# A change to a kernel

A Trainium2 kernel in Tile. Each change is traced through the code before it is run; then its result is given, and at the end why.

## The inputs

From the reference program:

~~~python
D_MODEL = 1024
BATCH = 1
SEQ = 256
DEPTH = 2
GRID_W = 64
CTX_LEN = 256
N_MIXERS = 2
N_ATT_LAYERS = (DEPTH + 1) // 2
N_MLSTM_LAYERS = DEPTH // 2
ATT_HEADS = 8
ATT_KV_HEADS = 2
ATT_GROUP = ATT_HEADS // ATT_KV_HEADS
ATT_HEAD_DIM = D_MODEL // ATT_HEADS
ROPE_PAIRS_PER_AXIS = ATT_HEAD_DIM // 4
ROPE_THETA = 10000.0
Q_BLOCK = 128
MLSTM_HEADS = 4
MLSTM_V_DIM = D_MODEL // MLSTM_HEADS
MLSTM_QK_DIM = MLSTM_V_DIM // 2
MLSTM_CONV_W = 3
MLSTM_CHUNK = 64
D_FF = 2816
N_MOD = 9
DEEPNORM_ALPHA = (2.0 * DEPTH) ** 0.25
DEEPNORM_BETA = (8.0 * DEPTH) ** -0.25
LN_EPS = 1e-5
RMS_EPS = 1e-6
DEPTH_2 = 1
N_HEADS = 8
HEAD_DIM = 64
V_DIM = 2 * HEAD_DIM
QK_WIDTH = N_HEADS * 2 * HEAD_DIM
ATTN_WIDTH = N_HEADS * V_DIM
SUBLN_EPS = 1e-5
LRU_WIDTH = D_MODEL
LRU_BLOCKS = 16
LRU_BLOCK_W = LRU_WIDTH // LRU_BLOCKS
CONV_WIDTH = 4
LRU_C = 8.0
N_GROUPS = 4
EXPERTS_PER_GROUP = 8
N_EXPERTS = N_GROUPS * EXPERTS_PER_GROUP
TOP_K_INNER = 2
EXPERT_FF = 512
ROUTER_BIAS_SCALE = 0.01
def setup_inputs(seed=0):
    out = dict(first_inputs(seed))
    for name, value in second_inputs(seed + 1).items():
        if name != "x":
            out[name + "_2"] = value
    return out
def setup_inputs(seed=0):
    import zlib
    import numpy as np
    out = dict(_drawn_inputs(seed))
    spreads = {}
    factors = {'att_q_gain': 8.0,
     'att_k_gain': 8.0,
     'ml_conv_b': 8.0,
     'ml_norm_g': 8.0,
     'lam_q1_2': 8.0,
     'b_rg_2': 26.897,
     'b_ig_2': 5.445,
     'b_rt_group_2': 15.097,
     'b_rt_expert_2': 9.683,
     'g_ple_2': 6.895}
    for name, (base, spread) in spreads.items():
        noise = np.random.default_rng([zlib.crc32(name.encode()), seed]).standard_normal(out[name].shape)
        drawn = base * np.exp(spread * noise) if base else spread * noise
        out[name] = __import__('jax').numpy.asarray(drawn.astype(out[name].dtype))
    for name, factor in factors.items():
        out[name] = (out[name] * factor).astype(out[name].dtype)
    return out
~~~

## The kernel

This version passes the check below. Parts that the changes do not touch are left out, as marked.

~~~python
import math
from contextlib import ExitStack
import numpy as np
import concourse.bass as bass
import concourse.tile as tile
from concourse import mybir
FP = mybir.dt.float32
FR = mybir.dt.float32r
AF = mybir.ActivationFunctionType
OP = mybir.AluOpType
AX = mybir.AxisListType
D = 1024
NF = 22
ALPHA = 4.0 ** 0.25
LN_EPS = 1e-5
RMS_EPS = 1e-6
PARTS = ((0, 8), (8, 7), (15, 7))
# ... lines 18 to 32 stand in the diff
CC = {}
NCC = {}
for _g, _l in (("con", (("ident", 128), ("onesD", 128), ("trif", 128), ("trib", 128))),
               ("rope", (("cos", 256), ("sin", 256))),
               ("con2", (("cmask", 512), ("prio", 8), ("before", 128), ("iota", 64)))):
    _n = 0
    for _name, _w in _l:
# ... lines 40 to 42 left out
class Act:
# ... lines 44 to 46 left out
    def tile(s, i):
        if s.t[i] is None:
            s.t[i] = s.k.slot(s.dt, name=s.name)
        return s.t[i]
    def __call__(s, c, lo=0, hi=None):
        o = (c % s.per) * s.nt
        return s.tile(c // s.per)[:, o + lo:o + (s.nt if hi is None else hi)]
class Split:
    def __init__(s, k, nt, name):
        s.h, s.l = Act(k, nt, FR, name + "h"), Act(k, nt, FR, name + "l")
class Kern:
    def __init__(s, tc, es, a):
        s.tc, s.nc, s.a, s.es = tc, tc.nc, a, es
        s.cst = s.pool(es, "cst", 1)
        s.ps = es.enter_context(tc.tile_pool(name="ps", bufs=8, space=bass.MemoryType.PSUM))
        nc = s.nc
        s.pc = s.cst.tile([128, NPC], FP, name="pc")
        nc.scalar.dma_start(s.pc, a["pc"])
        s.con = {}
        s.load_con("con", s.cst)
        s.ident = s.C("ident")
        s.onesD = s.C("onesD")
# ... lines 69 to 75 stand in the diff
    def load_con(s, g, pool):
        s.con[g] = pool.tile([128, NCC[g]], FP, name=g)
        s.nc.scalar.dma_start(s.con[g], s.a[g])
    def P(s, n):
        return s.pc[:, PC[n][0]:PC[n][1]]
    def pool(s, es, name, bufs, **k):
        return es.enter_context(s.tc.tile_pool(name=name, bufs=bufs, **k))
    def const(s, v):
        if v not in s.eps:
            t = s.cst.tile([128, 1], FP, name=f"k{len(s.eps)}")
            s.nc.gpsimd.memset(t, v)
            s.eps[v] = t
        return s.eps[v]
    def slot(s, dt=FP, n=1024, name="sl"):
        return s.pa.tile([128, 1040], dt, tag="a", name=name)[:, :n]
    def small(s, dt=FP, n=512, name="sm"):
        return s.pb.tile([128, 512], dt, tag="b", name=name)[:, :n]
    def bank(s, name="pb"):
        return s.ps.tile([128, 512], FP, tag="mm", name=name)
    def streams(s, es, units, raw=3, hl=5):
        s.wr = s.pool(es, "wr", raw)
        s.wh = s.pool(es, "wh", hl)
        s.stream, s.pos, s.ready = units, 0, []
    def _issue(s):
        nc = s.nc
        src, n, kind = s.stream[len(s.ready)]
        r = s.slot(n=n, name="araw") if kind == "r" else s.wr.tile([128, 1024], FP, tag="r", name="wraw")[:, :n]
        rv = r.rearrange("p (k c) -> p k c", k=src.shape[1]) if len(src.shape) == 3 else r
        s.tc.keep_in_program_order(nc.sync.dma_start(rv, src))
        if kind == "r":
            s.ready.append(r)
            return
        h = s.wh.tile([128, 1024], FR, tag="h", name="whi")[:, :n]
        l = s.wh.tile([128, 1024], FR, tag="l", name="wlo")[:, :n]
        nc.scalar.copy(h, r)
        nc.vector.tensor_sub(l, r, h.bitcast(FP))
        s.ready.append((h, l))
    def unit(s, w=None):
        while len(s.ready) < min(s.pos + 1 + s.LA, len(s.stream)):
# ... lines 115 to 127 left out
    def split(s, src, h, l):
        s.nc.scalar.copy(h, src)
        s.nc.vector.tensor_sub(l, src, h.bitcast(FP))
    def tproj(s, p, x, K, lo=0, hi=None, u=None):
        h, l = u or s.unit(128)
        for k in range(K):
            ins = s.mm3(p, (h[:, k], l[:, k]), x.h(k, lo, hi), x.l(k, lo, hi), k == 0, k == K - 1)
        return ins
# ... lines 136 to 161 left out
    def ada_steps(s, L, parts):
        nc = s.nc
        n = sum(w for _, w in parts) // 4
        st = {"i": 0}
# ... lines 166 to 176 left out
        def fin():
# ... lines 178 to 183 left out
            for pi, (c0, w) in enumerate(parts):
                gn = w // n
                ch = c0 // 128
                src = pt[:, :n].rearrange("p (t g x) -> p g t x", t=nt, g=4)[:, pi * gn:(pi + 1) * gn, :, 0:2]
# ... lines 188 to 198 left out
        for _ in range(n):
# ... lines 200 to 206 left out
    def coef(s, L, i, shift, scale, name):
# ... lines 208 to 210 left out
        bc = lambda ap: ap.unsqueeze(2).broadcast_to((128, 8, 2))
# ... lines 212 to 232 left out
    def stats(s, z, d):
# ... lines 234 to 241 left out
        sq = s.small(n=256, name="sq")
# ... lines 243 to 246 left out
    def ln_stats(s, z, eps=LN_EPS / ALPHA ** 2):
        nc = s.nc
        V = nc.vector
        mr = s.small(name="mr")
        nc.scalar.activation(mr[:, 0:1], s.SQ[z][:, 511:512], AF.Sqrt)
        pm = s.bank("pm")
        nc.tensor.matmul(pm, s.onesD, s.SQ[z], start=True, stop=True)
# ... lines 254 to 259 left out
        nc.scalar.activation(rs, rs, AF.Sqrt, bias=s.const(eps))
        V.reciprocal(rs, rs)
        return mean, rs
    def ln_apply(s, z, st, co, xo, slack=True, ds=range(8)):
# ... lines 264 to 284 left out
    def outs(s, x, K, nt, gate, last, ln, lo=0, fill=0):
# ... lines 286 to 299 left out
        def half(z, d):
            p = s.bank("py")[:, :256]
            ins = s.tproj(p, x, K, z * 256, z * 256 + 256, us[d - nb])
# ... lines 303 to 313 left out
        ins = half(1, nb)
# ... lines 315 to 322 left out
    def ffn(s, L, f, nt, skew, ln, lo=0, fill=0):
# ... lines 324 to 326 left out
        gate = None
        for part, (k0, kn) in enumerate(PARTS):
# ... lines 329 to 352 left out
            while j < kn:
                pa, pu = s.bank("pa")[:, :nt], s.bank("pu")[:, :nt]
# ... lines 355 to 360 left out
            if part == 0:
                gate = s.gatec(L, 2 + 6 * f, 0.5 / ALPHA, f"gc{L}{f}")
# ... lines 363 to 377 left out
    def load(s, dst, src):
        s.tc.keep_in_program_order(s.nc.sync.dma_start(dst, src))
    def attn(s, gate, ln):
        nc = s.nc
        V, A, G = nc.vector, nc.scalar, nc.gpsimd
# ... lines 383 to 398 left out
        def norms(ps, H):
            ss = s.st.tile([128, 4, 4], FP, tag="ss", name="ss")[:, :len(ps), :H]
            for j, p in enumerate(ps):
                sq = s.small(n=H * 128, name="sq")
# ... lines 403 to 407 left out
        def rope(p, rs, H, t, i, dst):
# ... lines 409 to 411 left out
            bc = lambda ap: ap.unsqueeze(1).broadcast_to((128, H, 128))
# ... lines 413 to 457 left out
        qT, es, pts = {}, {}, {}
        def queries(hd):
            qT[hd] = transposed(lambda t: qn[hd // 4][t // 2][:, t % 2, hd % 4])
        def scores(hd):
            kh, kl = kT[hd // 4]
            qh, ql = qT.pop(hd)
            mx = s.st.tile([128, 2, 4], FP, tag="mx", name="mx")
            ps = [s.bank("psc") for _ in range(3)]
# ... lines 466 to 511 left out
        for _ in q0:
# ... lines 513 to 535 left out
    def gates(s):
        nc = s.nc
        V, A = nc.vector, nc.scalar
# ... lines 539 to 542 left out
        gi, gf, t1, t2 = g36("gi"), g36("gf"), g36("t1"), g36("t2")
# ... lines 544 to 550 left out
        A.activation(t1, t1, AF.Exp, scale=-1.0)
        A.activation(t1, t1, AF.Ln, bias=1.0)
# ... lines 553 to 558 left out
        M = gi
        V.tensor_tensor(F, F, M, OP.add)
        A.activation(F, F, AF.Exp, scale=-1.0)
# ... lines 562 to 567 left out
        for dst, src in ((mrow, M), (Er, F)):
# ... lines 569 to 578 left out
    def mlstm(s, gate, ln):
        nc = s.nc
        V, A, G = nc.vector, nc.scalar, nc.gpsimd
        x = s.x
        cw = s.P("ml_conv_w").rearrange("p (j c) -> p j c", j=3)
        cb = s.P("ml_conv_b")
        def qk(c, nt, h, l):
            p = s.bank("pqk")[:, :nt]
            s.tproj(p, x, 8, 0, nt)
            xs = s.slot(n=1032, name="cx")
# ... lines 589 to 626 left out
        st = {}
        def weights(hd, dr):
            sb, mb = st[hd]
            r = dr * 32 + hd
            M = mb[:, dr * 256:(dr + 1) * 256]
            el = s.small(name="el").rearrange("p (c q) -> p c q", c=2)
            ec = s.small(name="ec").rearrange("p (c q) -> p c q", c=2)
            fc, ft = (0, 1) if dr == 0 else (1, 0)
            for c in range(2):
                A.activation(ec[:, c], M, AF.Exp, scale=-1.0, bias=acol[:, 2 + c, r:r + 1])
            for c in range(2):
                cc = slice(c * 128, c * 128 + 128)
                V.scalar_tensor_tensor(el[:, c, cc], M[:, cc], acol[:, c, r:r + 1], tri[dr], OP.subtract, OP.max)
                A.activation(el[:, c, cc], el[:, c, cc], AF.Exp, scale=-1.0)
            ff = slice(ft * 128, ft * 128 + 128)
            A.activation(el[:, fc, ff], M[:, ff], AF.Exp, scale=-1.0, bias=acol[:, fc, r:r + 1])
            whc = s.small(FR, name="whc")
            wlc = s.small(FR, name="wlc")
            whl = s.small(FR, name="whl")
            wll = s.small(FR, name="wll")
            ecf, elf = ec.rearrange("p c q -> p (c q)"), el.rearrange("p c q -> p (c q)")
            V.scalar_tensor_tensor(ecf, sb[1], sc, ecf, OP.mult, OP.mult)
            s.split(ecf, whc, wlc)
            for q0, q1 in (((0, 256), (384, 512)) if dr == 0 else ((0, 128), (256, 512))):
                V.scalar_tensor_tensor(elf[:, q0:q1], sb[0][:, q0:q1], sc, elf[:, q0:q1], OP.mult, OP.mult)
                s.split(elf[:, q0:q1], whl[:, q0:q1], wll[:, q0:q1])
            st[hd, dr] = whc, wlc, whl, wll
# ... lines 654 to 711 left out
        og = [s.slot(name="og") for _ in range(2)]
# ... lines 713 to 733 left out
        next(go)
        next(go)
        for hd in range(4):
            if hd:
                weights(hd, 1)
            values(hd, 0)
            for _ in range(2):
                next(go, None)
            if hd < 3:
                if hd:
                    scores(hd + 1)
                weights(hd + 1, 0)
            values(hd, 1)
            for _ in range(2):
                next(go, None)
# ... lines 749 to 752 left out
        s.outs(o, 8, 256, gate, True, ln)
    @staticmethod
    def mix_units(a):
        T = lambda c: (a["w2_t"][c], 1024, "w")
        out = [T(c) for c in range(16, 32)]
        out += [T(0), T(8)]
        out += [(a["w2_v"][b, kp], 1024, "w") for b in range(2) for kp in range(4)]
        for hd in range(8):
            if hd < 7:
                out += [T(hd + 1), T(9 + hd)]
            out += [T(32 + hd), T(40 + hd)]
        out += [(a["w_lru"][d], 1024, "w") for d in range(8)] + [(a["w_attn"][d], 1024, "w") for d in range(8)]
        return out + [(a["w_out2"][b, kp], 1024, "w") for b in range(2) for kp in range(4)]
    def mix_coef(s, g, b):
        G = s.nc.gpsimd
        c = s.cst.tile([128, 2, 8], FP, name="cmix")
        G.tensor_tensor(c[:, 0], g, s.P("g_mix"), OP.mult)
        G.tensor_tensor(c[:, 1], b, s.P("g_mix"), OP.mult)
        s.cmix = g, b, c[:, 0], c[:, 1]
    def mix_norm(s, st):
# ... lines 773 to 776 left out
        for d in range(8):
            n = s.h[0](d)
            if st:
                e = nc.gpsimd if d > 5 else nc.vector
                e.tensor_tensor(n, n, st[0], OP.subtract)
                e.tensor_tensor(n, n, st[1], OP.mult)
            sq = s.small(n=256, name="sq")
            nc.scalar.activation(sq, n, AF.Square, scale=g[:, d:d + 1], bias=b[:, d:d + 1])
            nc.tensor.matmul(pq, s.onesD, sq, start=(d == 0), stop=(d == 7))
        rs = s.small(n=256, name="rs2")
        nc.scalar.activation(rs, pq, AF.Sqrt, bias=s.const(RMS_EPS))
        nc.vector.reciprocal(rs, rs)
        s.x = Split(s, 256, "x")
        for d in range(8):
            nc.scalar.activation(xg(d), s.h[0](d), AF.Identity, scale=g2[:, d:d + 1], bias=b2[:, d:d + 1])
            nc.vector.tensor_mul(xg(d), xg(d), rs)
# ... lines 793 to 799 stand in the diff
        x = s.x
        def tp():
            p = s.bank("pz")[:, :256]
            s.tproj(p, x, 8)
            return p
        F = lambda n: Act(s, 256, FP, n)
        t8 = s.small(n=64, name="t8")
        sp, e1, e2, e3, sp4, sp8 = (t8[:, 8 * i:8 * i + 8] for i in range(6))
        lam = s.P("lam")
        A.activation(e1, lam, AF.Abs)
        A.activation(e1, e1, AF.Exp, scale=-1.0)
        V.tensor_scalar_add(e2, e1, 2.0)
        V.reciprocal(e2, e2)
# ... lines 813 to 820 left out
        V.scalar_tensor_tensor(sp, e3, 2.0, sp, OP.mult, OP.add)
        V.tensor_scalar_mul(sp4, sp, 4.0)
        V.tensor_scalar_mul(sp8, sp, -8.0)
        lv = s.small(name="lv")
        lj = lv[:, 256:320]
        lv = lv[:, :256].rearrange("p (i d) -> p i d", i=4)
        s.load(lv, a["lam4"].partition_broadcast(128))
        lm = s.st.tile([128, 4], FP, tag="lm", name="lm")
        for i in range(2):
            V.scalar_tensor_tensor(lj, lv[:, 2 * i], 1.0, lv[:, 2 * i + 1], OP.mult, OP.mult, accum_out=lm[:, i:i + 1])
        A.activation(lm[:, 0:2], lm[:, 0:2], AF.Exp)
# ... lines 832 to 834 left out
        V.tensor_scalar_mul(gsub, s.P("g_subln"), 0.8)
        bd = [s.slot(name="bd").rearrange("p (c w) -> p c w", c=8) for _ in range(2)]
        for i in range(2):
            s.load(bd[i], a["w_gates"][:, i])
        xc, rg, ig, av, gg = F("xc"), F("rg"), F("ig"), F("av"), F("gg")
        hg = Split(s, 256, "hg")
        cw = s.P("w_conv").rearrange("p (j c) -> p j c", j=4)
        cb, br, bi = s.P("b_conv"), s.P("b_rg"), s.P("b_ig")
        for c in range(8):
            p = tp()
            xp = s.small(n=259, name="cx")
            G.memset(xp[:, 0:3], 0.0)
            A.copy(xp[:, 3:], p)
            y = xc(c)
            A.activation(y, p, AF.Identity, bias=cb[:, c:c + 1], scale=cw[:, 3, c:c + 1])
            for j in range(3):
                V.scalar_tensor_tensor(y, xp[:, j:j + 256], cw[:, j, c:c + 1], y, OP.mult, OP.add)
        for c in range(8):
            A.activation(gg(c), tp(), AF.Gelu_apprx_tanh)
        for c in range(8):
# ... lines 855 to 857 left out
            A.activation(rg(c), p[:, :256], AF.Sigmoid, bias=br[:, c:c + 1])
            A.activation(ig(c), p[:, 256:], AF.Sigmoid, bias=bi[:, c:c + 1])
        def lru():
            for c in range(8):
                A.activation(av(c), rg(c), AF.Exp, scale=sp8[:, c:c + 1])
                A.activation(rg(c), rg(c), AF.Tanh, scale=sp4[:, c:c + 1])
                if c % 4 == 3:
                    G.tensor_tensor(ig.tile(c // 4), ig.tile(c // 4), xc.tile(c // 4), OP.mult)
# ... lines 866 to 891 left out
        def scores(hd):
# ... lines 893 to 902 left out
            for t in range(2):
# ... lines 904 to 907 left out
                mx = s.st.tile([128, 2, 2], FP, tag="mx2", name="mx2")
# ... lines 909 to 927 left out
        def values(hd):
# ... lines 929 to 934 left out
            sq = s.small(n=256, name="osq")
            A.activation(sq, po, AF.Square)
            return sq
        def square_sums(hd, sq):
            ss = s.bank("pss")[:, :2]
            for t in range(2):
                nc.tensor.matmul(ss[:, t:t + 1], sq[:, t * 128:(t + 1) * 128], s.const(1.0 / 128), start=True, stop=True)
            V.tensor_copy(ssq[:, 2 * hd:2 * hd + 2], ss)
        def gates(hd):
# ... lines 944 to 946 left out
            if hd % 2 == 0:
                sab[hd // 2] = s.slot(name="sab").rearrange("p (i h t) -> p i h t", h=2, i=2)
            A.copy(sab[hd // 2][:, :, hd % 2], p.rearrange("p (i t) -> p i t", i=2))
        rec = lru()
        queries(0)
        vh = [s.slot(FR, name="vh2") for _ in range(2)]
        vl = [s.slot(FR, name="vl2") for _ in range(2)]
        for b in range(2):
            banks = [(t, s.bank("pv")) for t in range(2)]
            s.nproj(banks, x)
            for t, p in banks:
                s.split(p, vh[t][:, b * 512:(b + 1) * 512], vl[t][:, b * 512:(b + 1) * 512])
            next(rec)
        pthl = []
        for i in range(2):
            sl = s.slot(FR, name="pt")
            pthl.append((sl[:, :512], sl[:, 512:]))
        for hl in pthl:
            for t in hl:
                V.tensor_copy(t[:, 256:384], s.const(0.0).broadcast_to((128, 128)))
        sq = None
        for i in range(9):
# ... lines 969 to 976 left out
            if sq is not None:
                square_sums(i - 2, sq)
            if i:
                sq = values(i - 1)
            for _ in range(2):
                next(rec, None)
        for _ in rec:
            pass
        s.x = x = None
        for t in range(2):
            for b in range(2):
                p = s.bank("ptx")
                for j in range(4):
                    nc.tensor.transpose(p[:, j * 128:(j + 1) * 128], xs(b * 4 + j)[:, t * 128:(t + 1) * 128], s.ident)
                A.copy(x2[t][:, b * 512:(b + 1) * 512], p)
        mix = F("mix")
        for i in range(4):
            A.activation(sab[i], sab[i], AF.Sigmoid)
        for d in range(8):
# ... lines 996 to 1001 stand in the diff
                V.reciprocal(ssq, ssq)
        o = Split(s, 256, "o")
        for hd in range(8):
            pb = s.bank("pb")[:, :256]
            for t in range(2):
                dg = s.small(n=128, name="dg")
                V.tensor_scalar_mul(dg, s.ident, ssq[:, 2 * hd + t:2 * hd + t + 1])
                nc.tensor.matmul(pb[:, t * 128:(t + 1) * 128], s.const(1.0).broadcast_to((128, 128)), dg, start=True, stop=True)
            V.scalar_tensor_tensor(ot(hd), pb, gsub, ot(hd), OP.mult, OP.mult)
            s.split(ot(hd), o.h(hd), o.l(hd))
        mx = Split(s, 256, "mx")
        for d in range(8):
            p = s.bank("pa")[:, :256]
# ... lines 1015 to 1030 stand in the diff
        for pr in pairs:
            for kk in range(4):
                for nm in ("w_e_gate", "w_e_up"):
                    for i in range(2):
                        out.append(a[nm][2 * pr + i].rearrange("(k p) f -> p k f", p=128)[:, 2 * kk:2 * kk + 2])
            for k in range(4):
                for i in range(2):
                    out.append(a["w_e_down"][2 * pr + i, k * 128:(k + 1) * 128, None, :])
# ... lines 1039 to 1117 stand in the diff
            V.tensor_tensor(tmp, vals, bc(mx, n), OP.is_equal)
            V.tensor_tensor(tmp, tmp, s.C("prio")[:, 8 - n:].unsqueeze(1).broadcast_to((128, 2, n)), OP.mult)
            V.tensor_reduce(m1, tmp, AX.X, OP.max)
            V.tensor_tensor(dst, tmp, bc(m1, n), OP.is_equal)
        gl = lg[:, :, 0:4]
# ... lines 1123 to 1148 stand in the diff
        nc.tensor.matmul(pp[:, 32:64], s.C("before"), M[:, 1], start=True, stop=False)
        nc.tensor.matmul(pp[:, 32:64], ones, M[:, 0], start=False, stop=True)
        nc.tensor.matmul(pp[:, 64:96], ones, M[:, 0], start=True, stop=False)
# ... lines 1152 to 1180 stand in the diff
                V.tensor_tensor(oh[:, t], iota.unsqueeze(1).broadcast_to((128, 4, 64)),
                                pm[:, t, 4 * q:4 * q + 4].unsqueeze(2).broadcast_to((128, 4, 64)), OP.is_equal)
            xe = Act(s, 256, FP, "xe")
            for d in range(0, 8, 2):
                p = s.bank("pxe")
                for j in range(2):
                    for t in range(2):
                        dd = slice((d + j) * 128, (d + j + 1) * 128)
# ... lines 1189 to 1195 stand in the diff
                wo = s.small(n=256, name="wo").rearrange("p (t i c) -> p t i c", t=2, i=2)
                for t in range(2):
                    for i in range(2):
                        V.tensor_scalar(wo[:, t, i], iota, pm[:, t, e0 + i:e0 + i + 1], cw[:, t, e0 + i:e0 + i + 1], OP.is_equal, OP.mult)
                    nc.tensor.transpose(pc[:, t * 128:(t + 1) * 128], wo[:, t].rearrange("p i c -> p (i c)"), s.ident)
                cwt = s.small(n=256, name="cwt")
                A.copy(cwt, pc[:, :256])
                pg, pu = s.bank("peg"), s.bank("peu")
                for kk in range(4):
                    for p in (pg, pu):
                        w = [s.munit() for _ in range(2)]
                        for k2 in range(2):
                            k = 2 * kk + k2
                            for i in range(2):
                                c0 = (2 * pr + i) * 64
                                nc.tensor.matmul(p[64 * i:64 * i + 64], xe(k)[:, c0:c0 + 64], w[i][:, k2], start=(k == 0), stop=(k == 7),
                                                 tile_position=(0, 64 * i))
                hh = s.small(name="hh")
                A.activation(hh, pg, AF.Silu)
                V.tensor_mul(hh, hh, pu)
                pt = s.bank("pht")
                for k in range(4):
                    nc.tensor.transpose(pt[:, k * 128:(k + 1) * 128], hh[:, k * 128:(k + 1) * 128], s.ident)
                hT = s.small(name="hT").rearrange("p (k c) -> p k c", k=4)
                A.copy(hT, pt.rearrange("p (k c) -> p k c", k=4))
                py = [s.bank("pey") for _ in range(2)]
                for k in range(4):
                    w = [s.munit() for _ in range(2)]
# ... lines 1224 to 1227 left out
                ye = s.slot(name="ye")
                for b in range(2):
                    A.copy(ye[:, b * 512:(b + 1) * 512], py[b])
                for t in range(2):
                    for b in range(2):
                        pc = s.bank("pyc")
                        bb = slice(b * 512, b * 512 + 512)
                        nc.tensor.matmul(pc, cwt[:, t * 128:(t + 1) * 128], ye[:, bb], start=True, stop=True)
# ... lines 1236 to 1251 stand in the diff
        a = s.a
        return [a["w_pp"][b].rearrange("p (k c) -> p k c", k=2) for b in range(2)] + \
               [a["w_pg"][b, kp].rearrange("p (k c) -> p k c", k=2) for b in range(2) for kp in range(4)]
    def ple_load(s, sl):
        s.pT = sl.rearrange("p (k t) -> p k t", k=2)
        s.load(s.pT, s.a["pT"].rearrange("(k p) t -> p k t", p=128))
    def ple_pre(s):
        nc = s.nc
        late = lambda dt, n: s.slot(dt, name=n) if s.w2 is None else s.w2.tile([128, 1024], dt, tag="w2", name=n)
        s.pp = [late(FP, "pp") for _ in range(2)]
        for b in range(2):
            w = s.munit()
            for t in range(2):
# ... lines 1265 to 1267 left out
                nc.scalar.copy(s.pp[t][:, b * 512:(b + 1) * 512], p)
        s.keep = [t[:, :1] for t in s.pp]
        s.wg = []
        for i in range(8):
            r = s.munit()
            h = s.slot(FR, name="wpgh").rearrange("p (k c) -> p k c", k=2)
            l = late(FR, "wpgl").rearrange("p (k c) -> p k c", k=2)
# ... lines 1275 to 1285 stand in the diff
            p = s.bank("ptt")[:, :256]
            for t in range(2):
# ... lines 1288 to 1294 stand in the diff
                p = s.bank("pgate")
                bb = slice(b * 512, b * 512 + 512)
                s.nproj([(t, p)], x, s.wg[4 * b:4 * b + 4])
                sg = s.small(name="sg")
                A.activation(sg, p, AF.Sigmoid, scale=ss[:, t:t + 1])
                V.tensor_mul(sg, sg, s.pp[t][:, bb])
                V.tensor_add(x2[t][:, bb], x2[t][:, bb], sg)
                A.activation(sg, x2[t][:, bb], AF.Square, accum_out=s2[:, t, b:b + 1])
            V.tensor_tensor(s2[:, t, 0:1], s2[:, t, 0:1], s2[:, t, 1:2], OP.add)
            A.activation(s2[:, t, 0:1], s2[:, t, 0:1], AF.Sqrt, bias=s.const(RMS_EPS), scale=1.0 / D)
            V.reciprocal(s2[:, t, 0:1], s2[:, t, 0:1])
            V.scalar_tensor_tensor(x2[t], x2[t], s2[:, t, 0:1], gf, OP.mult, OP.mult)
            nc.sync.dma_start(out[t * 128:(t + 1) * 128], x2[t])
# ... lines 1308 to 1310 left out
def body(tc, a, stages, dbg=None):
    nc = tc.nc
    with ExitStack() as es:
        s = Kern(tc, es, a)
        s.st = s.pool(es, "st", 4)
        s.pa = s.pool(es, "pa", NA)
        s.pb = s.pool(es, "pb", NB)
        run = lambda n: n in stages
        first, rest = ada_plan()
        u = []
        if run("f00"):
# ... lines 1322 to 1328 left out
            fu = iter(fu)
            def take(n):
                for _ in range(min(n, len(needs))):
                    if needs.pop(0):
                        u.append(next(fu))
            gs = s.ffn_units(a, 0, 0)
            for i, g in enumerate(gs):
# ... lines 1336 to 1340 left out
        units = {"att": s.attn_units, "ml": s.mlstm_units, "mix": s.mix_units}
# ... lines 1342 to 1347 left out
        ew = es.enter_context(ExitStack())
        s.streams(ew, u)
# ... lines 1350 to 1354 left out
        if run("f00"):
            s.ada_setup()
            s.one0 = s.cst.tile([128, 8, 2], FP, name="one0")
            for q, (L, p) in enumerate(first):
# ... lines 1359 to 1361 left out
                dd = slice(2 * q, 2 * q + 2)
# ... lines 1363 to 1365 left out
        def norm(L, i, co, nt, hout=True, lo=0):
            st = {}
            def ln(z, stt, ds=range(8)):
                if z is None:
# ... lines 1370 to 1374 left out
                if 7 in ds and (hout or z == 0):
                    s.later.append(lambda: s.ln_affine(z, L, i, nc.gpsimd))
            return ln
        if run("f00"):
# ... lines 1379 to 1381 left out
        if run("att"):
            s.attn(s.gatec(0, 5, 1 / ALPHA, "ga"), norm(0, 1, lambda: (s.m(0, 6), s.m(0, 7)), 512))
        if run("f01"):
            s.ffn(0, 1, 512, True, norm(0, 2, lambda: (s.m(1, 0), s.m(1, 1)), 512))
        if run("f10"):
            s.ffn(1, 0, 512, True, norm(1, 0, lambda: (s.m(1, 3), s.m(1, 4)), 512, hout=False))
        if run("ml"):
            s.mlstm(s.gatec(1, 5, 1 / ALPHA, "gm"), norm(1, 1, lambda: (s.m(1, 6), s.m(1, 7)), 256))
        if run("f11"):
            def fin(z, stt):
                if z is None:
# ... lines 1393 to 1395 left out
            s.ffn(1, 1, 256, False, fin)
        if run("mix") or run("moe") or run("out"):
            if stages[0] == "mix":
                nc.sync.dma_start(s.h[0].tile(0).rearrange("p (k t) -> p k t", t=256), h0[:, 0:4, :256])
                nc.sync.dma_start(s.h[0].tile(1).rearrange("p (k t) -> p k t", t=256), h0[:, 4:8, :256])
            s.con["con2"] = s.slot(n=NCC["con2"], name="con2")
            s.load(s.con["con2"], a["con2"])
# ... lines 1403 to 1432 stand in the diff
                s.ple(x2, a["out"])
            elif dbg is not None:
                for t in range(2):
                    nc.sync.dma_start(dbg[t * 128:(t + 1) * 128], x2[t])
        elif dbg is not None:
            s.do_later()
            for z in range(1 if "ml" in stages else 2):
# ... lines 1440 to 1442 left out
def cols(v):
    v = np.asarray(v).reshape(-1, 8, 128)
    return v.transpose(2, 0, 1).reshape(128, -1)
def constants():
    c = {g: np.zeros((128, n), np.float32) for g, n in NCC.items()}
    put = lambda n, v: c[CC[n][0]].__setitem__((slice(None), slice(*CC[n][1:])), v)
    put("ident", np.eye(128))
    put("onesD", np.full((128, 128), 1.0 / D))
# ... lines 1451 to 1457 left out
    put("cos", lay(cos))
    put("sin", lay(sin))
    i = np.arange(128)
    put("trif", np.where(i[:, None] <= i[None, :], 0.0, 3e38))
    put("trib", np.where(i[:, None] >= i[None, :], 0.0, 3e38))
    k = np.arange(256)
    msk = np.stack([np.where(k[None] <= (t * 128 + i)[:, None], 3e38, np.finfo(np.float32).min) for t in range(2)], 1)
    put("cmask", msk.reshape(128, 512))
    put("prio", np.arange(8, 0, -1.0)[None])
    put("before", i[:, None] < i[None, :])
    put("iota", np.arange(64.0)[None])
    return c
def prep(inp):
    g = {k: np.asarray(v) for k, v in inp.items()}
    o = {}
    o["h0"] = np.ascontiguousarray(np.concatenate([g["x"][0].T, g["ctx"][0].T], 1))
    pc = np.zeros((128, NPC), np.float32)
    put = lambda n, v: pc.__setitem__((slice(None), slice(*PC[n])), v)
    put("c", cols(g["c"]))
    put("cc", cols(g["c_ctx"]))
    put("ada_b", cols(g["ada_b"].reshape(2, 9 * D)))
    put("ln_g", cols(g["ln_g"]))
    put("ln_b", cols(g["ln_b"]))
    put("ml_conv_w", cols(g["ml_conv_w"]))
    put("ml_conv_b", cols(g["ml_conv_b"]))
    put("ml_norm_g", cols(g["ml_norm_g"]))
    put("g_mix", cols(g["g_mix_2"]))
    put("w_conv", cols(g["w_conv_2"]))
    put("b_conv", cols(g["b_conv_2"]))
    put("lam", cols(g["lru_lambda_2"]))
# ... lines 1488 to 1493 stand in the diff
        pc[r * 32:r * 32 + 4, PC["gate_b"][0]] = gb[i]
    o["pc"] = pc
    o.update(constants())
    o["ada_w"] = g["ada_w"]
    st = lambda w: np.ascontiguousarray(w.reshape(w.shape[0] // 128, 128, -1, 128).transpose(2, 1, 0, 3).reshape(w.shape[1] // 128, 128, -1))
    mv = lambda w: np.ascontiguousarray(w.reshape(4, 2, 128, -1, 512).transpose(3, 0, 2, 1, 4).reshape(w.shape[1] // 512, 4, 128, 1024))
    o["ffn_in"] = np.stack([np.stack([st(g["ffn_w_in"][L, f]) for f in range(2)]) for L in range(2)])
# ... lines 1501 to 1507 left out
    for r, i in enumerate((0, 2, 1, 3)):
# ... lines 1509 to 1514 left out
    o["w_lru"], o["w_attn"] = st(g["w_lru_br_2"][0]), st(g["w_attn_br_2"][0])
    o["w_out2"] = mv(g["w_out_2"][0])
    bd = np.zeros((128, 2, 8, 128), np.float32)
    for i, n in enumerate(("w_rg_2", "w_ig_2")):
        for c in range(8):
            for z in range(2):
# ... lines 1521 to 1527 stand in the diff
    for n in ("w_e_gate", "w_e_up", "w_e_down"):
        o[n] = g[n + "_2"][0]
    o["pT"] = np.ascontiguousarray(g["p_2"][0, 0].T)
    o["w_pg"] = mv(g["w_ple_gate_2"][0])
    o["w_pp"] = np.ascontiguousarray(g["w_ple_proj_2"][0].reshape(2, 128, 2, 512).transpose(2, 1, 0, 3).reshape(2, 128, 1024))
    sw = lambda v: v.reshape(2, 2, 32)[:, ::-1].reshape(128)
# ... lines 1534 to 1536 left out
STAGES = ("f00", "att", "f01", "f10", "ml", "f11", "mix", "moe", "out")
def kernel(**inputs):
# ... lines 1539 to 1542 left out
    a = {n[3:]: nc.dram_tensor(n, v.shape, mybir.dt.from_np(v.dtype), kind="ExternalInput").ap() for n, v in arrays.items()}
    a["out"] = nc.dram_tensor("out_0", (256, D), FP, kind="ExternalOutput").ap()
# ... lines 1545 to 1547 left out
    return r.results[0]["out_0"].reshape(1, 256, D)
~~~

## The check

Each version is built for the chip and then run in the instruction-level simulator with its race detector on. The run must end, and the outputs must be finite and agree with the reference within bounds. A version can fail by a data race, a semaphore race, a deadlock, NaN or inf, wrong values, a read of memory that it has not written, or a refusal by the build. The simulator fills memory that was never written with NaN and refuses most reads of bytes that still belong to an earlier tile. Tile gives a tile its slot at its first write; tiles of one tag take their slots in the order in which the code first writes them, while other ready work may be reordered; a deadlock over slots is found when the kernel is built.

## Change 1, to the kernel above

~~~diff
--- before.py
+++ after.py
@@ -18,15 +18,15 @@
 NA, NB, NW2 = 28, 14, 12
 FILL, FILLP = 2, 5
 LAM = 26
-MG = 10
-PL = 16
+NE = 16
+PL = 14
 NQ = 4
 SK, SP = 3, 2
 PC = {}
 _n = 0
 for _name, _w in (("c", 8), ("cc", 8), ("ada_b", 144), ("ln_g", 48), ("ln_b", 48), ("ml_conv_w", 24),
                   ("ml_conv_b", 8), ("ml_norm_g", 8), ("g_mix", 8), ("w_conv", 32), ("b_conv", 8), ("lam", 8),
-                  ("b_rg", 8), ("b_ig", 8), ("gate_b", 1), ("g_subln", 1), ("g_ple", 8)):
+                  ("b_rg", 8), ("b_ig", 8), ("gate_b", 1), ("g_subln", 1), ("g_ple", 8), ("g_moe", 8)):
     PC[_name] = (_n, _n + _w)
     _n += _w
 NPC = _n
@@ -69,7 +69,7 @@
         s.eps = {}
         s.LA = 3
         s.later = []
-        s.mgates, s.keep = [], []
+        s.keep = []
     def C(s, n):
         g, i, j = CC[n]
         return s.con[g][:, i:j]
@@ -793,7 +793,7 @@
             s.split(xg(d), s.x.h(d), s.x.l(d))
         for d in range(8):
             nc.scalar.activation(s.h[0](d), s.h[0](d), AF.Identity, scale=g[:, d:d + 1], bias=b[:, d:d + 1])
-    def mixer(s, xs, x2):
+    def mixer(s, xs, x2, rt):
         nc = s.nc
         a = s.a
         V, G, A = nc.vector, nc.gpsimd, nc.scalar
@@ -996,6 +996,8 @@
             p = s.bank("pl")[:, :256]
             s.tproj(p, hg, 8)
             V.tensor_mul(mix(d), sab[d // 2][:, 1, d % 2], p)
+            if d > 1:
+                s.missue()
             if d == 0:
                 square_sums(7, sq)
                 A.activation(ssq, ssq, AF.Sqrt, bias=s.const(1e-5))
@@ -1015,16 +1017,23 @@
             s.tproj(p, o, 8)
             sga = sab[d // 2][:, 0, d % 2]
             V.tensor_mul(sga, sga, p)
-            ins = G.tensor_tensor(mix(d), mix(d), sga, OP.add)
+            G.tensor_tensor(mix(d), mix(d), sga, OP.add)
             s.split(mix(d), mx.h(d), mx.l(d))
-            if d == 4:
-                s.mgates = [ins]
+            if d > 1:
+                s.missue()
+        next(rt)
         for b in range(2):
             banks = [(t, s.bank("pw")) for t in range(2)]
             s.nproj(banks, mx)
             for t, p in banks:
                 bb = slice(b * 512, b * 512 + 512)
                 V.tensor_add(x2[t][:, bb], x2[t][:, bb], p)
+            if b == 0:
+                s.missue(4)
+            else:
+                mx = None
+                s.end_streams()
+            next(rt)
     @staticmethod
     def moe_units(a, pairs):
         out = []
@@ -1039,79 +1048,58 @@
         return out
     def mstream(s, units, la):
         s.mun, s.mready, s.mpos, s.mla = units, [], 0, la
-    def missue(s, gate=None):
-        n = len(s.mready)
-        if n == len(s.mun):
-            return
-        src = s.mun[n]
-        ar = s.w2 is None or s.mla < 3 or n % 2 == 0 and n < 24 * 16 or n > 24 * 16 + 1
-        if ar:
-            t = s.slot(name="mw")
-        else:
-            t = s.w2.tile([128, 1024], FP, tag="w2", name="mw2")
-        v = t.rearrange("p (k c) -> p k c", k=src.shape[1])
-        ins = nc_dma = s.nc.sync.dma_start(v, src)
-        s.tc.keep_in_program_order(ins)
-        if ar:
-            g = s.mgates[0 if n < 2 * MG else -1] if s.mgates else None
-            if g is not None:
-                s.tc.add_manual_dep(ins.ins, g.ins.name,
-                                    mybir.DependencyInfo(mybir.DependencyClass.NoSync, mybir.DependencyReason.DATA), reason="gate")
-        s.mready.append(v)
+    def missue(s, n=1):
+        for src, pool in s.mun[len(s.mready):len(s.mready) + n]:
+            t = s.slot(name="mw") if pool == "a" else s.w2.tile([128, 1024], FP, tag="w2", name="mw2")
+            v = t.rearrange("p (k c) -> p k c", k=src.shape[1])
+            s.load(v, src)
+            s.mready.append(v)
     def munit(s):
-        while len(s.mready) < min(s.mpos + 1 + s.mla, len(s.mun)):
-            s.missue()
+        s.missue(s.mpos + 1 + s.mla - len(s.mready))
         u = s.mready[s.mpos]
         s.mready[s.mpos] = None
         s.mpos += 1
         return u
-    def rms_scale(s, x, name):
-        nc = s.nc
-        ss = s.st.tile([128, 2], FP, tag=name, name=name)
-        for t in range(2):
-            sq = s.slot(name="sqn")
-            nc.scalar.activation(sq, x[t], AF.Square, accum_out=ss[:, t:t + 1])
-        nc.scalar.activation(ss, ss, AF.Sqrt, bias=s.const(RMS_EPS), scale=1.0 / D)
-        nc.vector.reciprocal(ss, ss)
-        return ss
     def route(s, x2):
         nc = s.nc
         a = s.a
         V, G, A = nc.vector, nc.gpsimd, nc.scalar
         bc = lambda ap, n: ap.unsqueeze(2).broadcast_to((128, 2, n))
-        gmo = s.slot(name="gmo")
-        s.load(gmo, a["g_moe"].partition_broadcast(128))
         wr = s.slot(n=836, name="wrt")
         wrt = wr[:, :288].rearrange("p (k e) -> p k e", e=36)
         brt = wr[:, 288:324]
         s.load(wrt, a["w_rt"])
         s.ple_load(wr[:, 324:])
         s.load(brt, a["b_rt"].partition_broadcast(128))
-        ss = s.rms_scale(x2, "mss")
-        tn = [s.slot(name="tn") for _ in range(2)]
-        th = [s.slot(FR, name="th") for _ in range(2)]
-        tl = [s.slot(FR, name="tl") for _ in range(2)]
+        G.tensor_tensor(wrt, wrt, s.P("g_moe").unsqueeze(2).broadcast_to((128, 8, 36)), OP.mult)
+        sq2 = s.st.tile([128, 2, 2], FP, tag="sq2", name="sq2")
         tT = Act(s, 256, FP, "tT")
-        for t in range(2):
-            V.scalar_tensor_tensor(tn[t], x2[t], ss[:, t:t + 1], gmo, OP.mult, OP.mult)
-        for d in range(0, 8, 2):
-            p = s.bank("ptt")
-            for j in range(2):
-                for t in range(2):
-                    nc.tensor.transpose(p[:, j * 256 + t * 128:j * 256 + t * 128 + 128],
-                                        tn[t][:, (d + j) * 128:(d + j + 1) * 128], s.ident)
-            ins = A.copy(tT.tile(d // 4)[:, (d % 4) * 256:(d % 4) * 256 + 512], p)
-        s.mgates.append(ins)
-        for t in range(2):
-            s.split(tn[t], th[t], tl[t])
-        pl = s.bank("plg")
+        pl = s.ps.tile([128, 512], FP, tag="mm", name="plg")
+        yield
+        for b in range(2):
+            for t in range(2):
+                A.activation(s.small(name="sqn"), x2[t][:, b * 512:(b + 1) * 512], AF.Square, accum_out=sq2[:, t, b:b + 1])
+            for d in range(4 * b, 4 * b + 4, 2):
+                p = s.bank("ptt")
+                for j in range(2):
+                    for t in range(2):
+                        nc.tensor.transpose(p[:, j * 256 + t * 128:j * 256 + t * 128 + 128],
+                                            x2[t][:, (d + j) * 128:(d + j + 1) * 128], s.ident)
+                V.tensor_copy(tT.tile(d // 4)[:, (d % 4) * 256:(d % 4) * 256 + 512], p)
+            if b == 0:
+                yield
         for t in range(2):
             for k in range(8):
                 nc.tensor.matmul(pl[:, t * 36:(t + 1) * 36], tT(k)[:, t * 128:(t + 1) * 128], wrt[:, k], start=(k == 0), stop=(k == 7))
+        ss = s.st.tile([128, 2], FP, tag="mss", name="mss")
+        V.tensor_tensor(ss, sq2[:, :, 0], sq2[:, :, 1], OP.add)
+        A.activation(ss, ss, AF.Sqrt, bias=s.const(RMS_EPS), scale=1.0 / D)
+        V.reciprocal(ss, ss)
         T = lambda n, w=8: s.rt.tile([128, 2, w], FP, name=n)
         M, cw, pm = T("M", 32), T("cw", 32), T("pm", 32)
         lg = T("lg", 36)
-        V.tensor_tensor(lg, pl[:, :72].rearrange("p (t e) -> p t e", t=2), brt.unsqueeze(1).broadcast_to((128, 2, 36)), OP.add)
+        for t in range(2):
+            V.scalar_tensor_tensor(lg[:, t], pl[:, t * 36:(t + 1) * 36], ss[:, t:t + 1], brt, OP.mult, OP.add)
         one2 = lambda n: s.rt.tile([128, 2], FP, name=n)
         m1, gx, gw, t1, t2, w1, w2 = (one2(n) for n in ("rm1", "gx", "gw", "rt1", "rt2", "w1", "w2"))
         def first(vals, mx, n, dst, tmp):
@@ -1123,26 +1111,18 @@
         og, o1, o2, tm, fs, eg = T("og", 4), T("o1"), T("o2"), T("tm"), T("fs"), T("eg", 4)
         V.tensor_reduce(gx, gl, AX.X, OP.max)
         first(gl, gx, 4, og, tm[:, :, :4])
-        V.tensor_tensor(eg, gl, bc(gx, 4), OP.subtract)
-        A.activation(eg, eg, AF.Exp)
-        V.tensor_reduce(gw, eg, AX.X, OP.add)
-        V.reciprocal(gw, gw)
-        for g in range(4):
-            fg = lg[:, :, 4 + 8 * g:12 + 8 * g]
-            if g == 0:
-                V.tensor_tensor(fs, fg, bc(og[:, :, 0], 8), OP.mult)
-            else:
-                V.tensor_tensor(tm, fg, bc(og[:, :, g], 8), OP.mult)
-                V.tensor_tensor(fs, fs, tm, OP.add)
+        f4 = T("f4", 32).rearrange("p t (g e) -> p t g e", e=8)
+        ob = og.unsqueeze(3).broadcast_to((128, 2, 4, 8))
+        V.tensor_tensor(f4, lg[:, :, 4:].rearrange("p t (g e) -> p t g e", e=8), ob, OP.mult)
+        V.tensor_reduce(fs, f4.rearrange("p t g e -> p t e g"), AX.X, OP.add)
         V.tensor_reduce(t1, fs, AX.X, OP.max)
         first(fs, t1, 8, o1, tm)
         V.scalar_tensor_tensor(fs, o1, -3e38, fs, OP.mult, OP.add)
         V.tensor_reduce(t2, fs, AX.X, OP.max)
         first(fs, t2, 8, o2, tm)
         V.tensor_tensor(tm, o1, o2, OP.add)
-        for g in range(4):
-            gg = slice(8 * g, 8 * g + 8)
-            V.tensor_tensor(M[:, :, gg], tm, bc(og[:, :, g], 8), OP.mult)
+        eb = lambda ap: ap.unsqueeze(2).broadcast_to((128, 2, 4, 8))
+        V.tensor_tensor(M.rearrange("p t (g e) -> p t g e", e=8), eb(tm), ob, OP.mult)
         pp = s.bank("ppos")
         ones = s.const(1.0).broadcast_to((128, 128))
         nc.tensor.matmul(pp[:, 0:32], s.C("before"), M[:, 0], start=True, stop=True)
@@ -1152,29 +1132,40 @@
         nc.tensor.matmul(pp[:, 64:96], ones, M[:, 1], start=False, stop=True)
         V.scalar_tensor_tensor(pm, pp[:, 0:64].rearrange("p (t e) -> p t e", t=2), 1.0, M, OP.add, OP.mult)
         V.tensor_scalar_add(pm, pm, -1.0)
-        V.tensor_sub(t2, t2, t1)
-        A.activation(t2, t2, AF.Exp)
-        V.tensor_scalar_add(w1, t2, 1.0)
-        V.reciprocal(w1, w1)
-        V.tensor_mul(w1, w1, gw)
-        V.tensor_mul(w2, w1, t2)
-        V.tensor_tensor(o1, o1, bc(w1, 8), OP.mult)
-        V.tensor_tensor(o2, o2, bc(w2, 8), OP.mult)
-        V.tensor_tensor(o1, o1, o2, OP.add)
-        for g in range(4):
-            V.tensor_tensor(cw[:, :, 8 * g:8 * g + 8], o1, bc(og[:, :, g], 8), OP.mult)
-        mc = s.rt.tile([128, 4], FP, name="mc")
-        ni = s.rt.tile([128, 1], mybir.dt.int32, name="ni")
-        V.tensor_reduce(mc[:, 0:1], pp[:, 64:96], AX.X, OP.max)
-        for i in range(3):
-            V.tensor_scalar(mc[:, i + 1:i + 2], mc[:, 0:1], 64.0 * (i + 1), None, OP.is_gt)
-        V.tensor_reduce(mc[:, 0:1], mc[:, 1:4], AX.X, OP.add)
-        V.tensor_copy(ni, mc[:, 0:1])
-        return th, tl, pm, cw, ni
-    def rounds(s, x2, th, tl, pm, cw, mid=None):
+        th = [s.slot(FR, name="th") for _ in range(2)]
+        tl = [s.slot(FR, name="tl") for _ in range(2)]
+        for t in range(2):
+            A.activation(th[t], x2[t], AF.Copy, scale=ss[:, t:t + 1])
+            V.scalar_tensor_tensor(tl[t], x2[t], ss[:, t:t + 1], th[t].bitcast(FP), OP.mult, OP.subtract)
+        def weights():
+            V.tensor_tensor(eg, gl, bc(gx, 4), OP.subtract)
+            A.activation(eg, eg, AF.Exp)
+            V.tensor_reduce(gw, eg, AX.X, OP.add)
+            V.reciprocal(gw, gw)
+            V.tensor_sub(t2, t2, t1)
+            A.activation(t2, t2, AF.Exp)
+            V.tensor_scalar_add(w1, t2, 1.0)
+            V.reciprocal(w1, w1)
+            V.tensor_mul(w1, w1, gw)
+            V.tensor_mul(w2, w1, t2)
+            V.tensor_tensor(o1, o1, bc(w1, 8), OP.mult)
+            V.tensor_tensor(o2, o2, bc(w2, 8), OP.mult)
+            V.tensor_tensor(o1, o1, o2, OP.add)
+            V.tensor_tensor(cw.rearrange("p t (g e) -> p t g e", e=8), eb(o1), ob, OP.mult)
+            mc = s.rt.tile([128, 4], FP, name="mc")
+            ni = s.rt.tile([128, 1], mybir.dt.int32, name="ni")
+            V.tensor_reduce(mc[:, 0:1], pp[:, 64:96], AX.X, OP.max)
+            for i in range(3):
+                V.tensor_scalar(mc[:, i + 1:i + 2], mc[:, 0:1], 64.0 * (i + 1), None, OP.is_gt)
+            V.tensor_reduce(mc[:, 0:1], mc[:, 1:4], AX.X, OP.add)
+            V.tensor_copy(ni, mc[:, 0:1])
+            return ni
+        s.routed = th, tl, pm, cw, weights
+        yield
+    def rounds(s, x2, th, tl, pm, cw, early=None, mid=None):
         nc = s.nc
         V, G, A = nc.vector, nc.gpsimd, nc.scalar
-        iota = s.C("iota")
+        iota, gm = s.C("iota"), s.P("g_moe")
         for q in range(8):
             oh = s.small(FR, name="oh").rearrange("p (t e c) -> p t e c", t=2, e=4)
             for t in range(2):
@@ -1189,7 +1180,10 @@
                         ohf = oh[:, t].rearrange("p e c -> p (e c)")
                         nc.tensor.matmul(p[:, j * 256:(j + 1) * 256], th[t][:, dd], ohf, start=(t == 0), stop=False)
                         nc.tensor.matmul(p[:, j * 256:(j + 1) * 256], tl[t][:, dd], ohf, start=False, stop=(t == 1))
-                A.copy(xe.tile(d // 4)[:, (d % 4) * 256:(d % 4) * 256 + 512], p)
+                for j in range(2):
+                    A.activation(xe(d + j), p[:, j * 256:(j + 1) * 256], AF.Copy, scale=gm[:, d + j:d + j + 1])
+            if early and q == 0:
+                early()
             for pr in range(2):
                 e0 = 4 * q + 2 * pr
                 pc = s.bank("pcw")
@@ -1236,16 +1230,18 @@
                         V.tensor_add(x2[t][:, bb], x2[t][:, bb], pc)
                 if mid:
                     mid(2 * q + pr)
-    def moe(s, x2, ple=None):
-        nc = s.nc
-        th, tl, pm, cw, ni = s.route(x2)
-        s.rounds(x2, th, tl, pm, cw, ple)
-        n = nc.values_load(ni[0:1, 0:1], min_val=0, max_val=3)
-        with s.tc.For_i(0, n, 1):
+    def moe(s, x2, mid=None):
+        nc = s.nc
+        th, tl, pm, cw, weights = s.routed
+        r = {}
+        def early():
+            ni = weights()
+            r["n"] = nc.values_load(ni[0:1, 0:1], min_val=0, max_val=3)
+        s.rounds(x2, th, tl, pm, cw, early, mid)
+        with s.tc.For_i(0, r["n"], 1):
             for v in s.keep:
                 nc.gpsimd.tensor_copy(v, v)
-            s.mgates = []
-            s.mstream(s.moe_units(s.a, range(16)), 2)
+            s.mstream([(u, "a") for u in s.moe_units(s.a, range(16))], 2)
             nc.vector.tensor_scalar_add(pm, pm, -64.0)
             s.rounds(x2, th, tl, pm, cw)
     def ple_units(s):
@@ -1275,11 +1271,13 @@
             s.split(r, h, l)
             s.wg.append((h, l))
             s.keep += [h[:, 0, :1], l[:, 0, :1]]
+        s.gf = s.slot(name="gf")
+        s.load(s.gf, s.a["g_final"].partition_broadcast(128))
+        s.keep.append(s.gf[:, :1])
     def ple(s, x2, out):
         nc = s.nc
         V, G, A = nc.vector, nc.gpsimd, nc.scalar
-        gf = s.slot(name="gf")
-        s.load(gf, s.a["g_final"].partition_broadcast(128))
+        gf = s.gf
         x = Split(s, 256, "x3")
         gp = s.P("g_ple")
         for d in range(8):
@@ -1288,7 +1286,11 @@
                 nc.tensor.transpose(p[:, t * 128:t * 128 + 128], x2[t][:, d * 128:(d + 1) * 128], s.ident)
             A.activation(x.h(d), p, AF.Copy, scale=gp[:, d:d + 1])
             V.scalar_tensor_tensor(x.l(d), p, gp[:, d:d + 1], x.h(d).bitcast(FP), OP.mult, OP.subtract)
-        ss = s.rms_scale(x2, "pss1")
+        ss = s.st.tile([128, 2], FP, tag="pss1", name="pss1")
+        for t in range(2):
+            A.activation(s.slot(name="sqn"), x2[t], AF.Square, accum_out=ss[:, t:t + 1])
+        A.activation(ss, ss, AF.Sqrt, bias=s.const(RMS_EPS), scale=1.0 / D)
+        V.reciprocal(ss, ss)
         s2 = s.st.tile([128, 2, 2], FP, tag="s2", name="s2")
         for t in range(2):
             for b in range(2):
@@ -1403,30 +1405,40 @@
             x2 = [s.slot(name="x2") for _ in range(2)]
             s.rt = s.pool(es, "rt", 1, side="right")
             s.w2 = None
+            pu = [(u, "a") for u in s.ple_units()] if run("out") else []
+            un = [(u, "a" if i < NE or i >= NE + NW2 and (i - NE) % 2 or i >= 24 * PL else "w")
+                  for i, u in enumerate(s.moe_units(a, range(16)))] if run("moe") else []
+            un[24 * PL:24 * PL] = pu
+            s.mstream(un if run("moe") else pu, LAM if run("moe") else 3)
+            def end_streams():
+                ew.close()
+                if run("moe"):
+                    s.w2 = s.pool(es, "w2", NW2)
+            s.end_streams = end_streams
+            rt = s.route(x2)
             if run("mix"):
                 if stages[0] == "mix":
                     s.mix_coef(s.const(1.0).broadcast_to((128, 8)), s.const(0.0).broadcast_to((128, 8)))
                     s.mix_norm(None)
-                s.mixer(s.h[0], x2)
+                s.mixer(s.h[0], x2, rt if run("moe") else iter(range(9)))
                 s.h = None
             else:
                 for t in range(2):
                     nc.sync.dma_start(x2[t], a["x2in"][t * 128:(t + 1) * 128])
-            ew.close()
+                end_streams()
+                if run("moe"):
+                    for _ in range(3):
+                        next(rt)
             if run("moe"):
-                s.w2 = s.pool(es, "w2", NW2)
-                un = s.moe_units(a, range(16))
-                if run("out"):
-                    un[24 * PL:24 * PL] = s.ple_units()
-                s.mstream(un, LAM)
                 def mid(pr):
                     if not run("out"):
                         return
+                    if pr == PL - 3:
+                        s.mla = 7
                     if pr == PL - 1:
                         s.ple_pre()
                 s.moe(x2, mid)
             elif run("out"):
-                s.mstream(s.ple_units(), 3)
                 s.ple_load(s.slot(n=512, name="pT"))
                 s.ple_pre()
             if run("out"):
@@ -1488,6 +1500,7 @@
     put("b_rg", cols(g["b_rg_2"].reshape(-1)))
     put("b_ig", cols(g["b_ig_2"].reshape(-1)))
     put("g_ple", cols(g["g_ple_2"]))
+    put("g_moe", cols(g["g_moe_2"]))
     put("g_subln", g["g_subln_2"].reshape(128, 1))
     gb = g["ml_gate_b"].reshape(4, 4)
     for r, i in enumerate((0, 2, 1, 3)):
@@ -1521,7 +1534,7 @@
                 bd[z * 64:z * 64 + 64, i, c, z * 64:z * 64 + 64] = g[n][0, 2 * c + z]
     o["w_gates"] = bd
     o["lam4"] = np.stack([g[n][0] for n in ("lam_q1_2", "lam_k1_2", "lam_q2_2", "lam_k2_2")])
-    o["g_moe"], o["g_final"] = g["g_moe_2"][0], g["g_final_2"]
+    o["g_final"] = g["g_final_2"]
     wr = np.concatenate([g["w_rt_group_2"][0], g["w_rt_expert_2"][0].transpose(1, 0, 2).reshape(D, 32)], 1)
     o["w_rt"] = np.ascontiguousarray(wr.reshape(8, 128, 36).transpose(1, 0, 2))
     o["b_rt"] = np.concatenate([g["b_rt_group_2"][0], g["b_rt_expert_2"][0].reshape(32)])
~~~

### Trace

1. The hunks, in order.
   - Constants: `MG` becomes `NE = 16`, `PL` goes 16→14, `pc` gains `g_moe` (8 columns).
   - `Kern.__init__`: `mgates` goes.
   - `mixer`: takes generator `rt`, issues expert weights early (tag `a`, sync queue), closes the stream pools itself.
   - `missue`/`munit`: each unit carries its pool, `a` or `w2`.
   - `route`: becomes a generator; the router runs on raw `x2`, with `ss` applied to the logits; `f4` is new, `weights()` is deferred.
   - `rounds`: `g_moe` moves into the `xe` evacuation; `early` is called at q=0.
   - `moe`: `values_load` moves into `early`.
   - `ple_pre`/`ple`: `gf` is loaded early and kept; `rms_scale` is inlined.
   - `body`: unit list, `end_streams`, `mla = 7` at pair 11.
   - `prep`: `g_moe` goes into `pc`.

2. Generator trips. `next(rt)` runs before the `w_out2` loop, after b=0 and after b=1. The first stops before any read of `x2`. The second reads `x2[t][:, 0:512]`, already summed for b=0. The third reads the other half and goes on to `s.routed`. `tT` chunks 0–3 come from columns 0–511. The counts match the three yields.

3. Router arithmetic. Is the scale lost? `wrt` is multiplied by `s.P("g_moe")` in the same [p, k] layout that `cols` produces, and `lg[:, t]` is `pl * ss + brt`. `th` and `tl` carry `x2*ss`, and `xe(d + j)` is scaled by `gm[:, d + j]`, where the partition is the feature inside the chunk. The algebra agrees with the old form. The `scalar_tensor_tensor` has one PSUM input, which is the limit the Trainium skill gives for VectorE.

4. Operands of `f4`, `ob`, `eb`. Each has at most three free dims (t, g, e). The reduction view `p t e g` reduces g innermost into `fs` [128, 2, 8]. `weights()` later reads `pp[:, 64:96]`, `t1`, `t2`, `o1`, `o2` and `og`, none of them overwritten between. `pp` holds one bank of eight until then. Closed.

5. Early issues on tag `a` (28 slots). d=2..7 in two loops gives 12, and `missue(4)` makes 16 = `NE`, all `a`, so `s.w2` is not needed yet. At the last trip of the second loop the visible tiles are `x2` 2, `con2` 1, `sab` 1, `mix` 1, `o` 4, `mx` 4, `mw` 12: 25. After routing: `x2` 2, `con2` 1, `wr` 1, `mw` 16, `th`/`tl` 4, `xe` 2: 26. No stall there needs a later DMA.

6. Pool labels of the steady stream. The line is `"a" if i < NE or i >= NE + NW2 and (i - NE) % 2 or i >= 24 * PL else "w"`. Units 0–15 are `a`, 16–27 are `w` (12), and from 28 odd units are `a` and even ones `w`, up to 335. `w2` has `NW2 = 12` buffers. A pair consumes 24 units: 16 gate/up and 8 down.

7. What does each `w` tile wait for? The `w` sequence is 16, 17, …, 27, 28, 30, 32, …. The thirteenth, 28, reuses the slot of 16; 30 that of 17; 32→18; 34→19; 36→20; 38→21; 40→22; 42→23; 44→24. Check: once units 0–23 are consumed, the live `w` tiles are 24, 25, 26, 27 and 28, 30, …, 42, that is 4 + 8 = 12. Unit 44 needs a thirteenth slot, so it waits until unit 24 has been read.

8. When is 44 issued? `s.missue(s.mpos + 1 + s.mla - len(s.mready))` with `mla` = 26 brings the list to mpos + 27 entries. The first `munit` issues 16–26; at mpos=18 the unit issued is 44. Units 45, 46, 47, 48, 49 follow at mpos 19–23, all within pair 0. Units 45, 47 and 49 are `a` tiles.

9. Can 45 pass 44? `missue` uses `s.load`, which is `s.tc.keep_in_program_order(s.nc.sync.dma_start(dst, src))`. So 45 stays behind 44 on the sync queue, although its own `a` slot may be free.

10. Can pair 0 finish? Its own units 18–23 were issued long before, so the down projection fills `py`. Then comes `ye = s.slot(name="ye")`, a tile of tag `a`, whose first write `A.copy(ye[:, ...], py[b])` stands in the code after 45, 47 and 49. Tiles of one tag are first written in code order, so `ye` waits for 45, which waits for 44.

11. Can unit 24 be read without `ye`? Its reader is the first gate matmul of pair 1, into `pg = s.bank("peg")`. That bank has tag `mm`. The `pyc` banks of pair 0 come before it in code order, and their first write is `nc.tensor.matmul(pc, cwt[...], ye[:, bb], ...)`, which reads `ye`. Reordering other ready work does not help, since the first write of `peg` must follow that of `pyc`. The circle: 44 ← release of 24 ← `peg` of pair 1 ← `pyc` of pair 0 ← `ye` ← 45 ← 44.

12. Is this only a start effect of the 12 consecutive `w` units? From 52 on, unit i waits for i−24 (52→28, 54→30). At mpos=46 the issue is 72, needing 48 from pair 2. At mpos=47 it is 73, an `a` tile behind it. Then come `ye` of pair 1 and `xe` of q=1, both tag `a` after 73, and 48's matmul reads that `xe`. The same circle stands at a later pair boundary.

13. Does this count contradict the passing code, with the same `LAM = 26` and 12 buffers? There even units were `a` and odd ones `w`. At mpos=22 it issued 48 (`a`); at mpos=21 it issued 47 (`w`), needing 23, inside pair 0. The last issue of the pair was 49 (`w`), needing 25; `ye` is in another tag, and no `a` DMA stood between them. Unit 50 (`a`) came after `ye`. The old parity ended each pair on a `w`; the new one ends it on an `a` behind a stalled `w`. The removed `gate` dependency plays no part.

14. Remaining places. With `mla = 7` from pair 11, a negative count gives an empty slice. In `ple_pre` `w2` holds `pp` 2 + `wpgl` 8 = 10, and tag `a` stays under 28 with `gf`. `gf` is added to `s.keep` for the `For_i`. The growth of `pc`, `f4` and `sq2` is a few hundred bytes. No fault there.

15. Weighing. Arithmetic, operands and early slots hold. The circle of steps 7–11 follows from tag order and queue order, independent of timing, and is met in pair 0, when the scheduler has nothing left that it may place. Forecast: the build reports a deadlock over slots.

Verdict before the run: it deadlocks (chance of passing: 5 in 100).

### Result

The version deadlocked.

~~~text
DeadlockException: Deadlock detected!
Tile mw2_18474 (needed by I-18475, InstDMACopy from kernel.py::379) is waiting for a slot of tag 'w2' of pool 'w2' (bufs=12); all of that tag's slots are held by mw2_18386, mw2_18388, mw2_18390, mw2_18392, mw2_18398, mw2_18406, mw2_18414, mw2_18422, mw2_18430, mw2_18438, mw2_18446, mw2_18466.
If the tiles on a line above must be live at the same time, raise bufs= for their tag or give some of them another tag.
  line 1558, in kernel: with tile.TileContext(nc) as tc:
~~~

## Trying a fix

Steps 7 to 11 already found it. The requester `mw2_18474` is unit 44; the twelve listed holders are units 24–27 and 28, 30, …, 42. Labels must let every `a` unit up to 49 pass before `ye`; alternation from 24, with odd units `w`, does.

~~~diff
--- before.py
+++ after.py
@@ -1407,5 +1407,5 @@
             s.w2 = None
             pu = [(u, "a") for u in s.ple_units()] if run("out") else []
-            un = [(u, "a" if i < NE or i >= NE + NW2 and (i - NE) % 2 or i >= 24 * PL else "w")
+            un = [(u, "a" if i < NE or i >= 24 and i % 2 == 0 or i >= 24 * PL else "w")
                   for i, u in enumerate(s.moe_units(a, range(16)))] if run("moe") else []
             un[24 * PL:24 * PL] = pu
~~~

Units 16–23, 25, 27, 29 and 31 take the twelve slots. Units 33 to 47 then reuse those of 16 to 23, all read before `ye`; 49 may wait for 25, with no `a` unit behind it until pair 1. Later, unit i waits for i−24 with the same parity. Tag `a` gains units 24 and 26 and reaches about 28 of 28 at the first `munit`, with `xe` already placed. A later fault may still show. Chance of passing: 77 in 100.

The patched version passed the check.

The run confirms that the alternation from unit 24 builds and that the outputs agree; the patched version was not run on a chip. The patch cures the fault and adds no ordering. It keeps the pools, `LAM` and the 16 early units, but gives up slack in tag `a`: the forecast's 28 of 28 is a reckoning, not a reported count. By the same arithmetic, lowering `LAM` to 21 would be another place; no run tried it. That units 16 to 23 are read before `ye` rests on the down projection in lines 1224 to 1227, which are left out.

## Why change 1 failed

The deciding rule, that tiles of one tag are first written in code order, is stated with the check; the order of the loads on the sync queue comes from `keep_in_program_order` in `s.load`. Before the change, the parity kept odd units in `w2`: the last issue of pair 0, unit 49, waited for 25 with no `a` load between it and `ye`. The patched version has that parity from unit 24 on.

On a chip. The build stops while the instructions are being ordered, so no program exists and nothing reaches a chip.

The trace in hindsight. Steps 7–11 decided it, and the message confirms the count in step 7. The later circle of step 12, 72 waiting for 48, was not reached in the failing build. The patched version lacks it: 72 is an `a` unit there, and 73, which waits for 49, is the last issue of its pair. Step 13 pointed to the repair by showing why the old parity was safe. The patched version keeps the router rewrite and its operands, so its run supports steps 2–4 in the simulator. Step 14's claim that tag `a` "stays under 28" came without a printed sum.

To carry over. When a change reassigns prefetched tiles between two pools on one in-order DMA queue, find for each load the unit whose slot it reuses, and check that this unit's reader needs, directly or through other tiles, no tile whose first write must follow, in the order of its own tag, that of a load queued behind the first one.
